# A change to a kernel

A Trainium2 kernel in Tile. Each change is traced through the code before it is run; then its result is given, and at the end why.

## The reference

~~~python
import math
import jax, jax.numpy as jnp
from jax import lax
import numpy as np
D_MODEL = 1024
BATCH = 1
SEQ = 1024
DEPTH = 1
CHUNK = 64
D_MIX = D_MODEL
GM_GROUPS = 8
GM_GROUP_DIM = 64
GM_WIDTH = GM_GROUPS * GM_GROUP_DIM
GM_BLOCK = 128
DN_HEADS = 4
DN_HEAD_DIM = 128
DN_WIDTH = DN_HEADS * DN_HEAD_DIM
DN_CONV = 4
D_IN = 2 * GM_WIDTH + 4 * DN_WIDTH + 2 * DN_HEADS
D_FF = 2816
EPS = 1e-6
kernel_name = "hybrid_gmlp_gated_deltanet_macaron"
def rmsnorm(x, g):
    xf = x.astype(jnp.float32)
    y = xf * lax.rsqrt(jnp.mean(xf * xf, axis=-1, keepdims=True) + EPS)
    return (y * g.astype(jnp.float32)).astype(x.dtype)
def layernorm(x, g, b):
    xf = x.astype(jnp.float32)
    mu = jnp.mean(xf, axis=-1, keepdims=True)
    var = jnp.mean(jnp.square(xf - mu), axis=-1, keepdims=True)
    y = (xf - mu) * lax.rsqrt(var + EPS)
    return (y * g.astype(jnp.float32) + b.astype(jnp.float32)).astype(x.dtype)
def l2norm(x):
    return x * lax.rsqrt(jnp.sum(x * x, axis=-1, keepdims=True) + EPS)
def swiglu(x, w_gate, w_up, w_down):
    return (jax.nn.silu(x @ w_gate) * (x @ w_up)) @ w_down
def chunk_causal_mask(n):
    c = jnp.arange(n) // CHUNK
    return c[None, :] <= c[:, None]
def spatial_gating(u, v, w_s, b_s, ln_g, ln_b):
    B, T, _ = v.shape
    v = layernorm(v, ln_g, ln_b)
    nb = T // GM_BLOCK
    vb = v.reshape(B, nb, GM_BLOCK, GM_GROUPS, GM_GROUP_DIM)
    w = jnp.where(chunk_causal_mask(GM_BLOCK)[None], w_s, 0.0).astype(v.dtype)
    mixed = jnp.einsum('gij,bnjgc->bnigc', w, vb) + b_s.T[:, :, None].astype(v.dtype)
    return u * mixed.reshape(B, T, GM_WIDTH)
def causal_dwconv(x, w):
    K, C = w.shape
    return lax.conv_general_dilated(
        x, w[:, None, :].astype(x.dtype), window_strides=(1,), padding=[(K - 1, 0)],
        dimension_numbers=('NWC', 'WIO', 'NWC'), feature_group_count=C)
def gated_delta_rule(q, k, v, beta, g):
    B, T, H, Dk = q.shape
    Dv = v.shape[-1]
    C = CHUNK
    N = T // C
    scale = Dk ** -0.5
    def to_chunks(t):
        return t.reshape(B, N, C, H, *t.shape[3:]).swapaxes(2, 3)
    q, k, v = to_chunks(q * scale), to_chunks(k), to_chunks(v)
    beta, g = to_chunks(beta), to_chunks(g)
    g = jnp.cumsum(g, axis=-1)
    tri = jnp.tril(jnp.ones((C, C), bool))
    strict = jnp.tril(jnp.ones((C, C), bool), -1)
    decay = jnp.exp(jnp.where(tri, g[..., :, None] - g[..., None, :], -jnp.inf))
    k_beta = k * beta[..., None]
    v_beta = v * beta[..., None]
    L = jnp.where(strict, jnp.einsum('bnhid,bnhjd->bnhij', k_beta, k) * decay, 0.0)
    eye = jnp.eye(C, dtype=L.dtype)
    rhs = jnp.concatenate([v_beta, k_beta * jnp.exp(g)[..., None]], axis=-1)
    sol = lax.linalg.triangular_solve(L + eye, rhs, left_side=True, lower=True,
                                      unit_diagonal=True)
    u_c, w_c = sol[..., :Dv], sol[..., Dv:]
    attn = jnp.where(tri, jnp.einsum('bnhid,bnhjd->bnhij', q, k) * decay, 0.0)
    g_last = g[..., -1]
    k_dec = k * jnp.exp(g_last[..., None] - g)[..., None]
    q_dec = q * jnp.exp(g)[..., None]
    xs = tuple(jnp.moveaxis(t, 1, 0) for t in (q_dec, k_dec, u_c, w_c, attn, g_last))
    def step(S, inp):
        qd, kd, uc, wc, a, gl = inp
        v_new = uc - jnp.einsum('bhcd,bhde->bhce', wc, S)
        o = jnp.einsum('bhcd,bhde->bhce', qd, S) + jnp.einsum('bhij,bhje->bhie', a, v_new)
        S = S * jnp.exp(gl)[..., None, None] + jnp.einsum('bhcd,bhce->bhde', kd, v_new)
        return S, o
    S0 = jnp.zeros((B, H, Dk, Dv), q.dtype)
    _, o = lax.scan(step, S0, xs)
    return jnp.moveaxis(o, 0, 1).swapaxes(2, 3).reshape(B, T, H, Dv)
def setup_inputs(seed: int = 0) -> dict:
    key = jax.random.key(seed)
    ks = jax.random.split(key, 24)
    f32 = jnp.float32
    L = DEPTH
    def nrm(k, shape, scale):
        return jax.random.normal(k, shape, f32) * scale
    def gain(k, shape):
        return 1.0 + 0.05 * jax.random.normal(k, shape, f32)
    dt = jnp.exp(jax.random.uniform(ks[13], (L, DN_HEADS), f32, math.log(1e-3), math.log(1e-1)))
    return {
        "x": jax.random.normal(ks[0], (BATCH, SEQ, D_MODEL), f32),
        "ffn1_norm": gain(ks[1], (L, D_MODEL)),
        "ffn1_w_gate": nrm(ks[2], (L, D_MODEL, D_FF), D_MODEL ** -0.5),
        "ffn1_w_up": nrm(ks[3], (L, D_MODEL, D_FF), D_MODEL ** -0.5),
        "ffn1_w_down": nrm(ks[4], (L, D_FF, D_MODEL), D_FF ** -0.5),
        "mix_norm": gain(ks[5], (L, D_MODEL)),
        "w_in": nrm(ks[6], (L, D_MODEL, D_IN), D_MODEL ** -0.5),
        "gm_ln_g": gain(ks[7], (L, GM_WIDTH)),
        "gm_ln_b": nrm(ks[8], (L, GM_WIDTH), 0.02),
        "gm_w_s": nrm(ks[9], (L, GM_GROUPS, GM_BLOCK, GM_BLOCK), GM_BLOCK ** -0.5),
        "gm_b_s": 1.0 + nrm(ks[10], (L, GM_GROUPS, GM_BLOCK), 0.1),
        "dn_conv_w": nrm(ks[11], (L, DN_CONV, 3 * DN_WIDTH), DN_CONV ** -0.5),
        "dn_a_log": jnp.log(jax.random.uniform(ks[12], (L, DN_HEADS), f32, 1.0, 16.0)),
        "dn_dt_bias": dt + jnp.log(-jnp.expm1(-dt)),
        "dn_norm": gain(ks[14], (L, DN_HEAD_DIM)),
        "w_out": nrm(ks[15], (L, D_MIX, D_MODEL), D_MIX ** -0.5),
        "ffn2_norm": gain(ks[16], (L, D_MODEL)),
        "ffn2_w_gate": nrm(ks[17], (L, D_MODEL, D_FF), D_MODEL ** -0.5),
        "ffn2_w_up": nrm(ks[18], (L, D_MODEL, D_FF), D_MODEL ** -0.5),
        "ffn2_w_down": nrm(ks[19], (L, D_FF, D_MODEL), D_FF ** -0.5),
        "final_norm": gain(ks[20], (D_MODEL,)),
    }
def reference(x, ffn1_norm, ffn1_w_gate, ffn1_w_up, ffn1_w_down, mix_norm, w_in,
              gm_ln_g, gm_ln_b, gm_w_s, gm_b_s, dn_conv_w, dn_a_log, dn_dt_bias, dn_norm,
              w_out, ffn2_norm, ffn2_w_gate, ffn2_w_up, ffn2_w_down, final_norm):
    B, T, _ = x.shape
    split_at = [GM_WIDTH, 2 * GM_WIDTH, 2 * GM_WIDTH + 3 * DN_WIDTH,
                2 * GM_WIDTH + 4 * DN_WIDTH, 2 * GM_WIDTH + 4 * DN_WIDTH + DN_HEADS]
    for l in range(DEPTH):
        x = x + 0.5 * swiglu(rmsnorm(x, ffn1_norm[l]), ffn1_w_gate[l], ffn1_w_up[l], ffn1_w_down[l])
        h = rmsnorm(x, mix_norm[l])
        p = h @ w_in[l]
        u_a, v_a, qkv, z, b_raw, a_raw = jnp.split(p, split_at, axis=-1)
        y_a = spatial_gating(jax.nn.gelu(u_a), jax.nn.gelu(v_a), gm_w_s[l], gm_b_s[l],
                             gm_ln_g[l], gm_ln_b[l])
        qkv = jax.nn.silu(causal_dwconv(qkv, dn_conv_w[l])).astype(jnp.float32)
        q, k, v = jnp.split(qkv, 3, axis=-1)
        q = l2norm(q.reshape(B, T, DN_HEADS, DN_HEAD_DIM))
        k = l2norm(k.reshape(B, T, DN_HEADS, DN_HEAD_DIM))
        v = v.reshape(B, T, DN_HEADS, DN_HEAD_DIM)
        beta = jax.nn.sigmoid(b_raw.astype(jnp.float32))
        g = -jnp.exp(dn_a_log[l].astype(jnp.float32)) * jax.nn.softplus(
            a_raw.astype(jnp.float32) + dn_dt_bias[l].astype(jnp.float32))
        o = gated_delta_rule(q, k, v, beta, g)
        zg = jax.nn.silu(z.astype(jnp.float32)).reshape(B, T, DN_HEADS, DN_HEAD_DIM)
        y_b = (rmsnorm(o, dn_norm[l]) * zg).reshape(B, T, DN_WIDTH).astype(x.dtype)
        x = x + jnp.concatenate([y_a, y_b], axis=-1) @ w_out[l]
        x = x + 0.5 * swiglu(rmsnorm(x, ffn2_norm[l]), ffn2_w_gate[l], ffn2_w_up[l], ffn2_w_down[l])
    return rmsnorm(x, final_norm)
_drawn_inputs = setup_inputs
def setup_inputs(seed=0):
    import zlib
    import numpy as np
    out = dict(_drawn_inputs(seed))
    spreads = {}
    factors = {'gm_ln_g': 3.557, 'gm_ln_b': 8.0, 'dn_norm': 3.428, 'ffn2_norm': 3.485}
    for name, (base, spread) in spreads.items():
        noise = np.random.default_rng([zlib.crc32(name.encode()), seed]).standard_normal(out[name].shape)
        drawn = base * np.exp(spread * noise) if base else spread * noise
        out[name] = __import__('jax').numpy.asarray(drawn.astype(out[name].dtype))
    for name, factor in factors.items():
        out[name] = (out[name] * factor).astype(out[name].dtype)
    return out
~~~

## The kernel

This version passes the check below. Parts that the changes do not touch are left out, as marked.

~~~python
# ... lines 1 to 4 stand in the diff
from concourse import mybir
from concourse._compat import with_exitstack
F32 = mybir.dt.float32
F32R = mybir.dt.float32r
AF = mybir.ActivationFunctionType
ALU = mybir.AluOpType
PSUM = bass.MemoryType.PSUM
DRAM = bass.MemoryType.DRAM
P = 128
T = 1024
D = 1024
KC = 8
NCH = 22
HEADS = 4
EPS = 1e-6
C_ID, C_TRI, C_TSW, C_REM, C_E, C_O, C_ML, C_MA = range(8)
NCONST = 8
@with_exitstack
def block_kernel(ctx: ExitStack, tc, a, out):
    nc = tc.nc
    def pool(stack, name, bufs=1, space=None):
        kw = {} if space is None else {"space": space}
        return stack.enter_context(tc.tile_pool(name=name, bufs=bufs, reuse_waits="tile", **kw))
    cp = pool(ctx, "cp")
    xp = pool(ctx, "xp", 8)
# ... lines 30 to 37 left out
    def mm(*args, **kw):
        nc.tensor.matmul(*args, **kw)
    def mm3(o, lh, ll, rh, rl, first, last, **kw):
        mm(o, lh, rh, start=first, stop=False, **kw)
        mm(o, lh, rl, start=False, stop=False, **kw)
        mm(o, ll, rh, start=False, stop=last, **kw)
    def split(h, l, src):
        nc.scalar.copy(h, src)
        nc.vector.tensor_tensor(l, src, h, op=ALU.subtract)
    def grow(name):
        g = cp.tile([P, D], F32, tag="grow", name="grow")
        nc.scalar.dma_start(g, a[name].to_broadcast([P, D]))
# ... lines 50 to 52 left out
    def rstd_of(src, junk, n):
        ms = sm.tile([P, 1], F32, tag="ms", name="ms", bufs=4)
        nc.scalar.activation(junk, src, AF.Square, accum_out=ms)
        rs = sm.tile([P, 1], F32, tag="rs", name="rs", bufs=4)
        nc.vector.tensor_scalar(rs, ms, 1.0 / n, EPS, op0=ALU.mult, op1=ALU.add)
        rpow(rs, rs, 1)
        return rs
    def normed(xt, g, xn, junk=None):
        rs = rstd_of(xt, xn if junk is None else junk, D)
        nc.vector.scalar_tensor_tensor(xn, xt, rs, g, op0=ALU.mult, op1=ALU.mult)
        return xn
    def act_tile(p=ap, tag="actT", name="actT", dt=F32R, **kw):
        return p.tile([P, 2, 4, 512], dt, tag=tag, name=name, **kw)
    def acts():
        return [[act_tile() for _ in range(2)] for _ in range(2)]
    def transposed(pp, blk):
        ps = bank(*pp)
        for i in range(4):
            nc.tensor.transpose(ps[:, i * P:(i + 1) * P], blk(i), ident)
        return ps.rearrange("p (c n) -> p c n", c=4)
    def to_T(pp, blk, tt, dst):
        sl = slice(tt * P, tt * P + P)
        for q in range(2):
            pv = transposed(pp, lambda i: blk(q * 4 + i))
# ... lines 77 to 122 stand in the diff
            self.put("B22", i, b22, nc.vector)
# ... lines 124 to 133 stand in the diff
        hd = [dr.tile([2, P, T], F32, tag=f"hd{i}", name=f"hd{i}") for i in range(NCH // 2)]
        def gtile(dt, name):
            return gp.tile([P, 2, 512], dt, tag="gsp", name=name, bufs=7)
        def load_gu(c):
            raw = []
            for j in range(2):
                r = gp.tile([P, 2, 512], F32, tag="graw", name="graw", bufs=2)
                nc.sync.dma_start(r, wgu[c][:, j * 1024:(j + 1) * 1024].rearrange("p (s n) -> p s n", s=2))
                raw.append(r)
            a11, a12, a21, a22 = raw[0][:, 0], raw[0][:, 1], raw[1][:, 0], raw[1][:, 1]
            def comb(n, u, v, op):
                f = gp.tile([P, 512], F32, tag="sf", name=n, bufs=3)
                nc.gpsimd.tensor_tensor(f, u, v, op=op)
                return f
            def sp(n, src):
                t = gtile(F32R, "g" + n)
                split(t[:, 0], t[:, 1], src)
                return t.rearrange("p s (k n) -> p s k n", k=4)
            g = {}
            s1 = comb("s1", a21, a22, ALU.add)
            g["B11"] = sp("a11", a11)
            s2 = comb("s2", s1, a11, ALU.subtract)
            g["T2"] = sp("s2", s2)
            g["T1"] = sp("s1", s1)
            s3 = comb("s3", a11, a21, ALU.subtract)
            g["T3"] = sp("s3", s3)
            g["B21"] = sp("a12", a12)
            s4 = comb("s4", a12, s2, ALU.subtract)
            g["B22"] = sp("s4", s4)
            g["T4"] = sp("a22", a22)
            gu_s[c] = g
        def gu(c, pp, sl=slice(0, 512)):
            g = gu_s[c]
            w = sl.stop - sl.start
            pa, pb, pc, pd = (bank(*pp)[:, :w] for _ in range(4))
            def prod(p, n, first, last):
                wt, x = g[n], B[n]
# ... lines 171 to 178 stand in the diff
            prod(pb, "T2", True, True)
            nc.vector.tensor_tensor(p1, pb, p1, op=ALU.add)
            prod(pc, "T1", True, False)
            nc.vector.tensor_tensor(e, pc, p1, op=ALU.add)
            prod(pd, "T3", True, False)
            nc.vector.tensor_tensor(up[:, 1], pd, e, op=ALU.add)
            prod(pa, "B21", False, True)
            nc.scalar.activation(sg[:, 0], pa, AF.Silu)
            prod(pc, "B22", False, True)
            nc.vector.tensor_tensor(sg[:, 1], pc, p1, op=ALU.add)
            nc.scalar.activation(sg[:, 1], sg[:, 1], AF.Silu)
            nc.vector.tensor_tensor(sg[:, 1], sg[:, 1], up[:, 1], op=ALU.mult)
            prod(pd, "T4", False, True)
            nc.vector.tensor_tensor(up[:, 0], pd, p1, op=ALU.add)
            nc.vector.tensor_tensor(sg[:, 0], sg[:, 0], up[:, 0], op=ALU.mult)
# ... lines 194 to 209 stand in the diff
        def load_x(x, pairs, th, dh):
            for i, q in enumerate(pairs):
                ks = slice(2 * i, 2 * i + 2)
                nc.sync.dma_start(x[:, 0, ks], hd[q][:, :, th * 512:th * 512 + 512].rearrange("j p n -> p j n"))
                nc.sync.dma_start(x[:, 1, ks], wd[2 * q:2 * q + 2][:, :, dh * 512:dh * 512 + 512].rearrange("j p n -> p j n"))
        def unit(l, r):
            u = bp.tile([P, 2, 2, 2, 512], F32R, tag="cmb", name="unit", bufs=3)
            for i, s in enumerate((l, r)):
                split(u[:, 0, i], u[:, 1, i], s)
            return u
        def group(p0, m, first, last):
            n = 2 * m
            if m == 1:
                ts = [ap.tile([P, 2, 2, 2, 512], F32, tag="actT", name="hx") for _ in range(2)]
                x1, x2, x3, x4 = ts[0][:, 0], ts[1][:, 1], ts[0][:, 1], ts[1][:, 0]
            else:
# ... lines 226 to 242 stand in the diff
                    tsl = slice(t * P, t * P + P)
                    for j in range(2):
                        mm3(ps[t], u[:, 0, 0, j, tsl], u[:, 1, 0, j, tsl], u[:, 0, 1, j], u[:, 1, 1, j],
                            first and j == 0, last and j == 1, skip_group_check=True)
                    if evac is not None:
                        evac(t, ps[t])
            def to_x(t, f):
                def ev(i, p):
                    xv = xts[t + i][:, f * 512:f * 512 + 512]
                    nc.vector.scalar_tensor_tensor(xv, p, 0.5, xv, op0=ALU.mult, op1=ALU.add)
                return ev
            def to_acc(i, p):
# ... lines 255 to 282 stand in the diff
            ]
            ps = None
            for f, pp, start, stop, ev in plan:
                for kp in range(m):
                    def prep(f=f, kp=kp):
                        return f(kp, slice(2 * kp, 2 * kp + 2))
                    def run(u, pp=pp, kp=kp, start=start, stop=stop, ev=ev):
                        nonlocal ps
                        if start and kp == 0:
                            ps = [bank(*pp) for _ in range(4)]
                        mms(ps, u, start and kp == 0, stop and kp == m - 1, ev if kp == m - 1 else None)
                    yield prep, run
        def pair(q):
            raw = ap.tile([P, 2, 2, T], F32, tag="actT", name="hx")
            nc.sync.dma_start(raw[:, 0], hd[q].rearrange("j p n -> p j n"))
            nc.sync.dma_start(raw[:, 1], wd[2 * q:2 * q + 2].rearrange("j p n -> p j n"))
            def prep(i):
                t = bp.tile([P, 2, 2, T], F32R, tag="cmb", name="unit", bufs=3)
                for j in range(2):
                    split(t[:, 0, j], t[:, 1, j], raw[:, i, j])
                return t
            return prep
        units = chain(group(0, 1, True, False), group(2, 2, False, False), group(6, 2, False, True))
        ahead = []
        for prep, run in units:
            ahead.append((run, prep()))
            if len(ahead) > 2:
                r, u = ahead.pop(0)
                r(u)
        prep = pair(10)
        r, u = ahead.pop(0)
        r(u)
        w = [prep(0)]
        r, u = ahead.pop(0)
# ... lines 317 to 322 stand in the diff
                fs = slice(f * 512, f * 512 + 512)
                p = bank(*X)
                for j in range(2):
# ... lines 326 to 332 stand in the diff
    odram = out.rearrange("o (t p) d -> o t p d", p=P)[0]
    xd = dr.tile([8, P, D], F32, tag="xd", name="xd")
    def load_x(src, ts):
        xs = {}
        for t in ts:
            xs[t] = xp.tile([P, D], F32, tag="x", name="x")
            nc.sync.dma_start(xs[t], src[t])
        return xs
    nc.scalar.dma_start(ident, a["cst"][:, 0:P])
    xs = load_x(xdram, (0, 4))
    g = grow("ffn1_norm")
    xs.update(load_x(xdram, (1, 5, 2, 6, 3, 7)))
    bgd = [dr.tile([P, BL], F32, tag=f"bg{i}", name=f"bg{i}") for i in range(2)]
    with ExitStack() as f1:
        ps = psums(f1, (4, 4))
# ... lines 348 to 364 stand in the diff
                st["hT"] = acts()
# ... lines 366 to 374 stand in the diff
        ps_m, ps_a, ps_s = psums(mid, (3, 3, 2))
        wp = pool(mid, "wp")
        ep = pool(mid, "ep")
        ts = pool(mid, "ts")
        up = pool(mid, "up")
        tl = pool(mid, "tl")
        lv = pool(mid, "lv")
        kp = pool(mid, "kp")
        yblk = middle(tc, nc, a, locals())
    with ExitStack() as f2:
        ps = psums(f2, (4, 4))
# ... lines 386 to 392 stand in the diff
                to_T((ps[1], "ax"), lambda c: yblk(t, c), j, yT[i])
        xs = load_x(xd, chain(*order))
        def w_out(i):
            for ch in range(4):
                ws = []
                for s in range(2):
                    raw = gp.tile([P, 2, 512], F32, tag="graw", name="graw", bufs=2)
                    nc.sync.dma_start(raw, a["wo"][ch][s].rearrange("p (q n) -> p q n", q=2))
                    for q in range(2):
                        w = gp.tile([P, 2, 512], F32R, tag="gsp", name="wo", bufs=7)
                        split(w[:, 0], w[:, 1], raw[:, q])
                        ws.append(w.rearrange("p s (k n) -> p s k n", k=2))
                for j, t in enumerate(order[i]):
                    tsl = slice(j * P, j * P + P)
                    p = bank(ps[0], "mm")[:, :256]
                    for k in range(KC):
                        w, y = ws[k // 2], yT[i][k // 4]
# ... lines 410 to 431 stand in the diff
def diag(d):
    return d[:, :32 * P].rearrange("b (r n) -> b r n", n=P)[:, :, :32]
def middle(tc, nc, a, L):
    ts, up, lv, kp, wp, xp, dr, sm, ep, late = (L[n] for n in ("ts", "up", "lv", "kp", "wp", "xp", "dr", "sm", "ep", "tl"))
    ps_m, ps_a, ps_s = L["ps_m"], L["ps_a"], L["ps_s"]
    bgd = L["bgd"]
    hT, ident = L["hT"], L["ident"]
    bank, mm, mm3, split, rpow = L["bank"], L["mm"], L["mm3"], L["split"], L["rpow"]
    csa = kp.tile([P, NCONST - 1, P], F32, tag="kst", name="csa", bufs=3)
    nc.scalar.dma_start(csa, a["cst"][:, P:].rearrange("p (c n) -> p c n", n=P))
    def K(i):
        return csa[:, i - 1]
    def rows(name, w):
        t = ts.tile([P, w], F32, tag=name, name=name)
        nc.scalar.dma_start(t, a[name].to_broadcast([P, w]))
# ... lines 447 to 452 left out
    def load_w(src):
        raw = wp.tile([P, src.shape[-1]], F32, tag="raw", name="raw", bufs=2)
        nc.sync.dma_start(raw, src)
        s = wp.tile([P, 2, src.shape[-1]], F32R, tag="wk", name="wk", bufs=4)
        split(s[:, 0], s[:, 1], raw)
        return s
    def token_major(srcs, n, evac, act, tiles=range(8)):
        for _ in token_steps(srcs, n, evac, act, tiles):
            pass
    def token_steps(srcs, n, evac, act, tiles=range(8)):
        ws = [load_w(s).rearrange("p s (k n) -> p s k n", k=4) for s in srcs]
        for t in tiles:
            h = act[t // 4]
            tsl = slice((t % 4) * P, (t % 4) * P + P)
            ps = bank(ps_m, "mm")
# ... lines 468 to 471 left out
            yield
    sp = {n: dr.tile([8, P, 512], F32, tag="sp" + n, name="sp" + n) for n in "zvm"}
    def spill(n, ch, func=None):
        def f(t, ps):
            e = ep.tile([P, 256], F32, tag="ev", name="ev", bufs=2)
            if func is None:
                nc.vector.tensor_copy(e, ps[:, :256])
            else:
                nc.scalar.activation(e, ps[:, :256], func)
            nc.sync.dma_start(sp[n][t][:, ch * 256:ch * 256 + 256], e)
# ... lines 482 to 486 left out
    token_major([a["wz0"][0], a["wz0"][1]], 264, ev_z0, hT)
# ... lines 488 to 496 left out
    nc.vector.tensor_tensor(hv(xa), av, dtb.unsqueeze(2).to_broadcast([P, HEADS, 8]), op=ALU.add)
# ... lines 498 to 504 left out
    nc.vector.tensor_tensor(xa, xa, na, op=ALU.add)
    nc.vector.tensor_scalar(xa, xa, -1.0, None, op0=ALU.mult)
    nc.vector.tensor_tensor(hv(xa), hv(xa), alog.unsqueeze(2).to_broadcast([P, HEADS, 8]), op=ALU.mult)
    psg = bank(ps_a, "ax")
    for i, c in enumerate((C_TRI, C_TSW, C_REM, C_E, C_O)):
        mm(psg[:, i * 32:(i + 1) * 32], K(c), xa, start=True, stop=True)
# ... lines 511 to 514 left out
    psr = bank(ps_a, "ax")
# ... lines 516 to 521 left out
    def decay(h):
        el = xp.tile([P, 2, 512], F32, tag="x", name="EL")
        ea = xp.tile([P, 2, 512], F32, tag="x", name="EA")
        for hf in range(2):
            r0 = h * 8 + hf * 4
            grb = lv.tile([P, 512], F32, tag="VT", name="grb", bufs=2)
            nc.sync.dma_start(grb, grd[:, r0 * P:(r0 + 4) * P].to_broadcast([P, 512]))
            lv_, av_ = v4(el[:, hf]), v4(ea[:, hf])
            nc.gpsimd.tensor_tensor(lv_, K(C_ML).unsqueeze(1).to_broadcast([P, 4, P]), v4(grb), op=ALU.subtract)
            nc.gpsimd.tensor_tensor(lv_, lv_, b4(gc[:, r0:r0 + 4]), op=ALU.add)
            nc.scalar.activation(lv_, lv_, AF.Exp)
            for t in range(4):
                nc.vector.scalar_tensor_tensor(av_[:, t], grb[:, tl(t)], gc[:, r0 + t:r0 + t + 1], K(C_MA), op0=ALU.subtract, op1=ALU.add)
# ... lines 535 to 537 left out
    for i in range(2):
        z = late.tile([P, 512], F32, tag=f"L32{i}", name=f"L32{i}")
        nc.gpsimd.memset(z, 0.0)
        L32z.append(z)
# ... lines 542 to 547 left out
    def tl(t):
        return slice(t * P, (t + 1) * P)
    def big(name, bufs=1):
        p = {"VT": lv, "rv": lv, "aT": lv, "u": up}.get(name, late)
        return p.tile([P, 512], F32, tag=name, name=name, bufs=bufs)
    def small(name):
        return sm.tile([P, 4], F32, tag=name, name=name)
    def four(lf, rf, pp=(ps_a, "ax")):
        ps = bank(*pp)
        for t in range(4):
            mm(ps[:, tl(t)], lf(t), rf(t), start=True, stop=True)
        return ps
    def fourT(f):
        ps = bank(ps_a, "ax")
# ... lines 562 to 564 left out
    def proj_conv(blk, dsts):
        w = load_w(a["wqkv"][blk]).rearrange("p s (k n) -> p s k n", k=KC)
        prev = None
        for half in range(2):
            h = hT[half]
            ps = bank(ps_m, "mm")
            for k in range(KC):
                mm3(ps, w[:, 0, k], w[:, 1, k], h[k // 4][:, 0, k % 4], h[k // 4][:, 1, k % 4], k == 0, k == KC - 1)
            pad = ts.tile([P, 515], F32, tag="pad", name="pad", bufs=2)
# ... lines 574 to 578 left out
            nc.scalar.copy(pad[:, 3:515], ps)
            acc = ep.tile([P, 512], F32, tag="acc", name="acc", bufs=2)
            nc.vector.tensor_scalar(acc, pad[:, 0:512], cw[:, blk, 0:1], None, op0=ALU.mult)
            for j in range(1, 4):
                nc.vector.scalar_tensor_tensor(acc, pad[:, j:j + 512], cw[:, blk, j:j + 1], acc, op0=ALU.mult, op1=ALU.add)
            d = dsts[half]
            nc.scalar.activation(d, acc if len(d.shape) == 2 else v4(acc), AF.Silu)
    def sumsq_pow(junk, src, scale, add, name):
        ss = small("ss" + name)
        for t in range(4):
            nc.scalar.activation(junk(t), src(t), AF.Square, accum_out=ss[:, t:t + 1])
        r = small("r" + name)
        nc.vector.tensor_scalar(r, ss, scale, add, op0=ALU.mult, op1=ALU.add)
        rpow(r, r, 4)
        return r
    def keys(h, fill):
        kst = [kp.tile([P, 3, 512], F32, tag="kst", name="kst", bufs=3) for _ in range(2)]
# ... lines 596 to 599 left out
        for _ in range(4):
            next(fill, None)
        for hf in range(2):
            KT, kd, rw = (kst[hf][:, i] for i in range(3))
            cs = slice(h * 8 + hf * 4, h * 8 + hf * 4 + 4)
# ... lines 605 to 618 left out
    def substitute():
        Lb = late.tile([P, 32, 32], F32, tag="XS", name="Lb", bufs=2)
        nc.sync.dma_start(Lb, diag(Ld))
        X = kp.tile([P, 32, 32], F32, tag="kst", name="X", bufs=3)
        nc.scalar.dma_start(X, a["i32"].to_broadcast([P, 1024]).rearrange("p (r c) -> p r c", r=32))
        tb = big("vn", 2)
        for j in range(31):
            n, w = 31 - j, j + 1
            tv = tb[:, :n * w].rearrange("p (n w) -> p n w", w=w)
            nc.vector.tensor_tensor(tv, Lb[:, j + 1:, j:j + 1].to_broadcast([P, n, w]),
                                    X[:, j:j + 1, :w].to_broadcast([P, n, w]), op=ALU.mult)
            nc.vector.tensor_tensor(X[:, j + 1:, :w], X[:, j + 1:, :w], tv, op=ALU.subtract)
        nc.sync.dma_start(diag(bgd[0]), X)
        Z = late.tile([P, 32, 32], F32, tag="XS", name="Zb", bufs=2)
        nc.vector.tensor_copy(Z, X.rearrange("p r c -> p c r"))
        nc.sync.dma_start(diag(bgd[1]), Z)
    def head(h):
        U, WQ, KS, AT, RQ = [], [], [], [], []
        ZZ = []
        for hf in range(2):
            u = h * 2 + hf
            ks = kp.tile([P, 3, 512], F32, tag="kst", name="ks", bufs=3)
            nc.sync.dma_start(ks, kst_d[u].rearrange("p (a n) -> p a n", a=3))
            KS.append(ks)
            XS = late.tile([P, 2, 512], F32, tag="XS", name="XS", bufs=2)
# ... lines 644 to 646 left out
            for c in range(2):
                r = slice(c * 64 + 32, c * 64 + 64)
                q = slice(c * 64, c * 64 + 32)
                nc.sync.dma_start(v4(L32)[r, :, q], full(Ld, u)[r, :, q])
            X32, Z = XS[:, 0], XS[:, 1]
            pp = four(lambda t: L32[:, tl(t)], lambda t: Z[:, tl(t)])
            Pm = big("rv", 2)
            nc.scalar.copy(Pm, pp)
            qp = four(lambda t: X32[:, tl(t)], lambda t: Pm[:, tl(t)])
            nc.vector.tensor_tensor(Z, Z, qp, op=ALU.subtract)
            wq = xp.tile([P, 4, 256], F32, tag="x", name="wq")
            WQ.append(wq)
            wps = four(lambda t: ks[:, 2, tl(t)], lambda t: Z[:, tl(t)])
            wv = wps.rearrange("p (t c n) -> p t c n", t=4, c=2)
            nc.scalar.copy(wq[:, :, 0:64], wv[:, :, 0])
            nc.vector.tensor_copy(wq[:, :, 192:256], wv[:, :, 1])
            ZZ.append(Z)
        VT = [big("VT", 2) for _ in range(2)]
        proj_conv(8 + h, VT)
        proj_conv(h, [w[:, :, 64:192] for w in WQ])
        for hf in range(2):
            cs = slice(h * 8 + hf * 4, h * 8 + hf * 4 + 4)
# ... lines 669 to 671 left out
            up = four(lambda t: ZZ[hf][:, tl(t)], lambda t: rv[:, tl(t)])
            u = big("u", 2)
            nc.scalar.copy(u, up)
            wq, ks = WQ[hf], KS[hf]
            qps = fourT(lambda t: wq[:, t, 64:192])
            rq = sumsq_pow(lambda t: qps[:, tl(t)], lambda t: qps[:, tl(t)], P, P * EPS, "q")
            aps = four(lambda t: ks[:, 0, tl(t)], lambda t: wq[:, t, 64:192])
# ... lines 679 to 684 left out
            if hf == 0:
                oh = xp.tile([P, 8, P], F32, tag="x", name="oh")
                o_h[h] = oh
                S = late.tile([P, P], F32, tag="S", name="S", bufs=2)
                nc.gpsimd.memset(S, 0.0)
            kd = ks[:, 1]
            vn = big("vn", 2)
            ov = oh[:, hf * 4:hf * 4 + 4]
            for t in range(4):
                col = h * 8 + hf * 4 + t
                for c in range(2):
                    me = slice(c * 64, c * 64 + 64)
                    ot = slice(64 - c * 64, 128 - c * 64)
                    ps = bank(ps_s, "sc")
                    mm(ps[:, :P], wq[:, t, c * P:(c + 1) * P], S, start=True, stop=True)
                    nc.vector.tensor_tensor(vn[me, tl(t)], u[me, tl(t)], ps[me, :P], op=ALU.subtract)
                    nc.scalar.activation(ov[me, t], ps[ot, :P], AF.Copy, scale=ex[ot, 1, col:col + 1])
                    ds = bank(ps_s, "sc")
                    mm(ds[:, :P], kd[me, tl(t)], vn[me, tl(t)], start=True, stop=True)
                    Sn = late.tile([P, P], F32, tag="S", name="S", bufs=2)
                    nc.vector.scalar_tensor_tensor(Sn, S, ex[:, 3 + c, col:col + 1], ds[:, :P], op0=ALU.mult, op1=ALU.add)
                    S = Sn
            avp = four(lambda t: aT[:, tl(t)], lambda t: vn[:, tl(t)])
            nc.vector.tensor_tensor(ov, v4(avp), ov, op=ALU.add)
# ... lines 709 to 712 left out
            nc.vector.tensor_scalar(ro, sso, 1.0 / P, EPS, op0=ALU.mult, op1=ALU.add)
# ... lines 714 to 720 left out
    def tm(name, ch, ev):
        w = a[f"w{name}"][ch]
        token_major([w[0], w[1]], 256, ev, hT)
    def gm_consts():
# ... lines 725 to 727 left out
        bs = late.tile([P, 8], F32, tag="bs", name="bs")
        nc.scalar.dma_start(bs, a["gmb"])
        wsT = []
        for i in range(2):
# ... lines 732 to 734 left out
            wsT.append(w)
        return lng, lnb, bs, wsT
    def mix(t, v, gm):
        lng, lnb, bs, wsT = gm
        st = sm.tile([P, 6], F32, tag="bst", name="bst")
        nc.vector.bn_stats(st, v)
        mv = sm.tile([P, 2], F32, tag="bmv", name="bmv")
        nc.vector.bn_aggr(mv, st)
        rs = sm.tile([P, 1], F32, tag="brs", name="brs")
        nc.vector.tensor_scalar(rs, mv[:, 1:2], EPS, None, op0=ALU.add)
        rpow(rs, rs, 1)
        nc.vector.scalar_tensor_tensor(v, v, mv[:, 0:1], lng, op0=ALU.subtract, op1=ALU.mult)
        nc.vector.scalar_tensor_tensor(v, v, rs, lnb, op0=ALU.mult, op1=ALU.add)
    Vt = {}
    def ev_v(gm):
        def f(t, ps):
            if t % 2 == 0:
                Vt[t // 2] = kp.tile([P, 2, 512], F32, tag="kst", name="vm", bufs=3)
                nc.sync.dma_start(Vt[t // 2][:, :, 0:256], sp["v"][t:t + 2, :, 0:256].rearrange("t p n -> p t n"))
            Vs = Vt[t // 2]
            nc.scalar.activation(Vs[:, t % 2, 256:512], ps[:, :256], GELU)
            mix(t, Vs[:, t % 2], gm)
            if t % 2 == 1:
                for gh in range(2):
                    mp = bank(ps_a, "ax")
                    for g in range(4):
                        gg = gh * 4 + g
                        mm(mp[:, tl(g)], gm[3][gh][:, g], Vs[:, :, gg * 64:gg * 64 + 64], start=True, stop=True)
                    nc.vector.tensor_tensor(
                        Vs[:, :, gh * 256:gh * 256 + 256].rearrange("p t (g c) -> p g t c", g=4),
                        mp.rearrange("p (g t c) -> p g t c", g=4, t=2),
                        gm[2][:, gh * 4:gh * 4 + 4].unsqueeze(2).unsqueeze(3).to_broadcast([P, 4, 2, 64]), op=ALU.add)
                nc.sync.dma_start(sp["m"][t - 1:t + 1].rearrange("t p n -> p t n"), Vs)
        return f
    def ev_u(ch):
        def f(t, ps):
            e = ep.tile([P, 256], F32, tag="ev", name="ev", bufs=2)
            nc.scalar.activation(e, ps[:, :256], GELU)
            m = ep.tile([P, 256], F32, tag="acc", name="m", bufs=2)
            d = sp["m"][t][:, ch * 256:ch * 256 + 256]
            nc.sync.dma_start(m, d)
            nc.gpsimd.tensor_tensor(m, m, e, op=ALU.mult)
            nc.sync.dma_start(d, m)
        return f
    def steps(name, ch, ev):
        w = a[f"w{name}"][ch]
        return token_steps([w[0], w[1]], 256, ev, hT)
    fill = chain(token_steps([a["wz1"][0], a["wz1"][1]], 256, spill("z", 1), hT), steps("v", 0, spill("v", 0, GELU)))
# ... lines 783 to 793 left out
    for t in range(0, 8, 2):
        y = xp.tile([P, 2, 512], F32, tag="x", name="ya")
        nc.sync.dma_start(y, sp["m"][t:t + 2].rearrange("t p n -> p t n"))
        ya.append(y)
# ... lines 798 to 817 left out
def _layout(np, x, ffn1_norm, ffn1_w_gate, ffn1_w_up, ffn1_w_down, mix_norm, w_in, gm_ln_g, gm_ln_b, gm_w_s,
# ... lines 819 to 829 left out
    m = dict(
        x=x, ffn1_norm=ffn1_norm, mix_norm=mix_norm, ffn2_norm=ffn2_norm, final_norm=final_norm.reshape(1, D),
        f1gu=gu(ffn1_w_gate, ffn1_w_up), f1wd=ffn1_w_down.reshape(NCH, P, D),
        f2gu=gu(ffn2_w_gate, ffn2_w_up), f2wd=ffn2_w_down.reshape(NCH, P, D),
# ... lines 834 to 845 left out
def kernel(**inputs):
    import numpy as _np
    import concourse.bacc as _bacc
    import concourse.tile as _tile
    from concourse.bass_utils import run_bass_kernel_spmd as _run
# ... lines 851 to 853 left out
    for name, arr in laid.items():
        arrays[f"in_{name}_dram"] = arr
        args[name] = nc.dram_tensor(f"in_{name}_dram", arr.shape, mybir.dt.from_np(arr.dtype), kind="ExternalInput").ap()
# ... lines 857 to 862 left out
~~~

## The check

Each version is built for the chip and then run in the instruction-level simulator with its race detector on. The run must end, and the outputs must be finite and agree with the reference within bounds. A version can fail by a data race, a semaphore race, a deadlock, NaN or inf, wrong values, a read of memory that it has not written, or a refusal by the build. The simulator fills memory that was never written with NaN and refuses most reads of bytes that still belong to an earlier tile. Tile gives a tile its slot at its first write; tiles of one tag take their slots in the order in which the code first writes them, while other ready work may be reordered; a deadlock over slots is found when the kernel is built.

## Change 1, to the kernel above

~~~diff
--- before.py
+++ after.py
@@ -1,4 +1,5 @@
-from itertools import chain
+from functools import partial
+from itertools import chain, zip_longest
 from contextlib import ExitStack
 import concourse.bass as bass
 import concourse.tile as tile
@@ -77,46 +78,50 @@
             nc.scalar.copy(dst[q][:, 0, :, sl], pv)
             nc.vector.tensor_tensor(dst[q][:, 1, :, sl], pv, dst[q][:, 0, :, sl], op=ALU.subtract)
     class Combos:
-        def __init__(self, xts, g, qp, bp, pp):
-            self.xts, self.g, self.qp, self.bp, self.pp, self.B, self.f = xts, g, qp, bp, pp, {}, {}
-        def tile(self, n):
+        def __init__(self, g, qp, bp):
+            self.g, self.qp, self.bp, self.B, self.f = g, qp, bp, {}, {}
+        def put(self, n, i, src, eng):
             if n not in self.B:
                 if n in ("T1", "T3", "B21"):
                     self.B[n] = act_tile(self.bp, "cmb", n, bufs=3)
                 else:
                     self.B[n] = act_tile(name=n)
-            return self.B[n]
-        def put(self, n, i, src, eng):
-            t = self.tile(n)
-            sl = slice(i * P, i * P + P)
-            nc.scalar.copy(t[:, 0, :, sl], src)
-            eng.tensor_tensor(t[:, 1, :, sl], src, t[:, 0, :, sl], op=ALU.subtract)
-        def first(self, i):
-            f = [self.qp.tile([P, 2, 512], F32, tag="post", name="f", bufs=4) for _ in range(2)]
-            b11, t1, b12, t2 = (f[j][:, k].rearrange("p (c n) -> p c n", c=4) for j in range(2) for k in range(2))
-            self.f[i] = b11, t2
-            x1, x2 = (normed(self.xts[i + 4 * j], self.g, self.xts[i + 4 * j], f[j]) for j in range(2))
-            def tr(x, q):
-                return transposed(self.pp, lambda j: x[:, (q * 4 + j) * P:(q * 4 + j + 1) * P])
-            nc.scalar.copy(b11, tr(x1, 0))
-            self.put("B11", i, b11, nc.gpsimd)
-            yield
-            b12p = tr(x2, 0)
-            nc.vector.tensor_tensor(t1, b12p, b11, op=ALU.subtract)
-            nc.scalar.copy(b12, b12p)
-            b22p = tr(x2, 1)
+            t = self.B[n][:, :, :, i * P:i * P + P]
+            nc.scalar.copy(t[:, 0], src)
+            eng.tensor_tensor(t[:, 1], src, t[:, 0], op=ALU.subtract)
+        def first(self, i, pp, xs, xns, late=False):
+            u, v = (self.qp.tile([P, 2, 512], F32, tag="post", name="f", bufs=4) for _ in range(2))
+            for x, xn, junk in zip(xs, xns, (u, v)):
+                normed(x, self.g, xn, junk)
+            def tr(j, q):
+                return transposed(pp, lambda c: xns[j][:, (q * 4 + c) * P:(q * 4 + c + 1) * P])
+            (t3, t1), (t2, t4) = ((f[:, k].rearrange("p (c n) -> p c n", c=4) for k in range(2)) for f in (u, v))
+            b11p = tr(0, 0)
+            nc.scalar.copy(t3, b11p)
+            self.put("B11", i, b11p, nc.vector)
+            yield
+            b12p = tr(1, 0)
+            nc.vector.tensor_tensor(t1, b12p, t3, op=ALU.subtract)
+            b22p = tr(1, 1)
             nc.vector.tensor_tensor(t2, b22p, t1, op=ALU.subtract)
             self.put("T2", i, t2, nc.vector)
             yield
             self.put("T1", i, t1, nc.gpsimd)
             yield
-            nc.vector.tensor_tensor(b12, b22p, b12, op=ALU.subtract)
-            nc.scalar.copy(b11, b22p)
-            self.put("T3", i, b12, nc.gpsimd)
-            yield
-            b21p = tr(x1, 1)
-            nc.vector.tensor_tensor(t2, b21p, t2, op=ALU.subtract)
+            nc.gpsimd.tensor_tensor(t3, t2, t3, op=ALU.subtract)
+            self.put("T3", i, t3, nc.gpsimd)
+            yield
+            b21p = tr(0, 1)
+            nc.vector.tensor_tensor(t4, b21p, t2, op=ALU.subtract)
             self.put("B21", i, b21p, nc.vector)
+            yield
+            if late:
+                nc.scalar.copy(t2, b22p)
+                self.f[i] = t2, t4
+                return
+            self.put("B22", i, b22p, nc.vector)
+            yield
+            self.put("T4", i, t4, nc.gpsimd)
             yield
         def second(self, i):
             b22, t4 = self.f[i]
@@ -124,10 +129,10 @@
             yield
             self.put("T4", i, t4, nc.gpsimd)
             yield
-        def run(self, *parts):
-            for _ in zip(*(chain(*(getattr(self, p)(i) for p in ps)) for i, ps in parts)):
-                pass
-    def ffn(cb, wgu, wd, ps, gp, qp, bp, reload, emit, before={}):
+    def together(*parts):
+        for _ in zip_longest(*parts):
+            pass
+    def ffn(cb, wgu, wd, ps, gp, qp, bp, rest, emit, before={}):
         A, X = (ps[0], "mm"), (ps[1], "ax")
         gu_s = {}
         B = cb.B
@@ -171,8 +176,12 @@
                 for k in range(4):
                     mm3(p, wt[:, 0, k], wt[:, 1, k], x[:, 0, k, sl], x[:, 1, k, sl], first and k == 0, last and k == 3, skip_group_check=True)
             def post(n):
-                return qp.tile([P, 2, 512], F32, tag="post", name=n, bufs=4)[:, :, :w]
-            pe, up, sg = post("pe"), post("up"), post("sg")
+                return qp.tile([P, 2, 512], F32, tag="post", name=n, bufs=4)
+            if w == 512:
+                pe, up, sg = post("pe"), post("up"), post("sg")
+            else:
+                both, sg = post("pe"), post("sg")
+                pe, up, sg = both[:, :, :w], both[:, :, w:], sg[:, :, :w]
             p1, e = pe[:, 0], pe[:, 1]
             prod(pa, "B11", True, False)
             nc.scalar.copy(p1, pa)
@@ -194,16 +203,14 @@
             nc.sync.dma_start(hd[c // 2][c % 2].rearrange("p (b n) -> p b n", b=2)[:, :, sl], sg)
         load_gu(0)
         gu(0, A, slice(0, 256))
-        cb.run((2, ("first", "second")), (3, ("first", "second")))
+        rest(X)
         gu(0, A, slice(256, 512))
-        xts = None
+        xts = {}
         for c in range(1, NCH):
             load_gu(c)
             gu(c, (A, X)[c % 2])
             for f in before.get(c, ()):
-                f()
-            if c == 2:
-                xts = reload()
+                f(xts)
         acc = [gtile(F32, "acc") for _ in range(2)]
         def accu(t):
             return acc[t // 2][:, t % 2]
@@ -226,17 +233,18 @@
                 x1, x3, x4, x2 = (ap.tile([P, 2, 4, 512], F32, tag="actT", name="hx") for _ in range(4))
             k0, k1 = range(p0, p0 + m), range(p0 + m, p0 + 2 * m)
             load_x(x1, k0, 0, 0)
+            load_x(x2, k1, 0, 0)
             load_x(x3, k0, 1, 1)
             load_x(x4, k1, 1, 1)
-            load_x(x2, k1, 0, 0)
-            def sub(o, u, v, op=ALU.subtract):
-                nc.gpsimd.tensor_tensor(o, u, v, op=op)
+            def sub(o, u, v, op=ALU.subtract, eng=nc.gpsimd):
+                eng.tensor_tensor(o, u, v, op=op)
+            other = nc.vector if first else nc.gpsimd
             st = {}
             for kp in range(m):
                 ks = slice(2 * kp, 2 * kp + 2)
                 s1, t1 = gtile(F32, "s1"), gtile(F32, "t1")
                 sub(s1, x3[:, 0, ks], x4[:, 0, ks], ALU.add)
-                sub(t1, x3[:, 1, ks], x1[:, 1, ks])
+                sub(t1, x3[:, 1, ks], x1[:, 1, ks], eng=other)
                 st[kp] = s1, t1
             def mms(ps, u, first, last, evac):
                 for t in range(4):
@@ -255,28 +263,35 @@
                 nc.vector.tensor_tensor(accu(i), p, accu(i), op=ALU.add)
             def new_acc(i, p):
                 nc.scalar.copy(accu(i), p)
+            def fold(t, f, i):
+                xv = xts[t][:, f * 512:f * 512 + 512]
+                nc.gpsimd.tensor_tensor(xv, xv, accu(i), op=ALU.add)
             def end_acc(i, p):
                 to_acc(i, p)
-                for t, f in ((i, 1), (i + 4, 1), (i + 4, 0)):
-                    to_x(t, f)(0, accu(i))
+                nc.scalar.mul(accu(i), accu(i), 0.5)
+                fold(i, 1, i)
+                fold(i + 4, 0, i)
+            def end_x(i, p):
+                to_x(4, 1)(i, p)
+                fold(i + 4, 1, i)
             def p1(kp, ks):
                 u = unit(x1[:, 0, ks], x1[:, 1, ks])
                 s1, t1 = st[kp]
-                sub(x3[:, 0, ks], x1[:, 0, ks], x3[:, 0, ks])
-                sub(x1[:, 0, ks], s1, x1[:, 0, ks])
-                sub(x3[:, 1, ks], x4[:, 1, ks], x3[:, 1, ks])
+                sub(x1[:, 0, ks], s1, x1[:, 0, ks], eng=other)
                 sub(x1[:, 1, ks], x4[:, 1, ks], t1)
                 return u
             def p2(kp, ks):
                 u = unit(x2[:, 0, ks], x2[:, 1, ks])
                 sub(x2[:, 0, ks], x2[:, 0, ks], x1[:, 0, ks])
                 sub(x2[:, 1, ks], x2[:, 1, ks], x1[:, 1, ks])
+                sub(x3[:, 0, ks], x4[:, 0, ks], x1[:, 0, ks])
+                sub(x3[:, 1, ks], x4[:, 1, ks], x3[:, 1, ks])
                 return u
             plan = [
                 (p1, A, True, False, new_acc if first else to_acc),
                 (p2, A, False, True, to_x(0, 0)),
                 (lambda kp, ks: unit(x1[:, 0, ks], x1[:, 1, ks]), X, True, True, end_acc if last else to_acc),
-                (lambda kp, ks: unit(*st[kp]), A, True, False, to_x(4, 1)),
+                (lambda kp, ks: unit(*st[kp]), A, True, False, end_x if last else to_x(4, 1)),
                 (lambda kp, ks: unit(x2[:, 0, ks], x4[:, 1, ks]), A, False, True, to_x(0, 1)),
                 (lambda kp, ks: unit(x3[:, 0, ks], x3[:, 1, ks]), X, True, False, to_x(4, 1)),
                 (lambda kp, ks: unit(x4[:, 0, ks], x2[:, 1, ks]), X, False, True, to_x(4, 0)),
@@ -317,6 +332,7 @@
         r(u)
         w.append(prep(1))
         h, w = w
+        done = [None, None]
         for t in range(8):
             tsl = slice(t * P, t * P + P)
             for f in range(2):
@@ -326,7 +342,13 @@
                     mm3(p, h[:, 0, j, tsl], h[:, 1, j, tsl], w[:, 0, j, fs], w[:, 1, j, fs], j == 0, j == 1)
                 xv = xts[t][:, fs]
                 nc.vector.scalar_tensor_tensor(xv, p, 0.5, xv, op0=ALU.mult, op1=ALU.add)
-            emit(t, xts[t])
+            done.append(emit(t, xts[t]))
+            for f in done[t:t + 1]:
+                if f is not None:
+                    f()
+        for f in done[8:]:
+            if f is not None:
+                f()
     def psums(stack, n):
         return [pool(stack, f"ps{i}", k, PSUM) for i, k in enumerate(n)]
     xdram = a["x"].rearrange("o (t p) d -> o t p d", p=P)[0]
@@ -348,17 +370,19 @@
         gp = pool(f1, "gp")
         qp = pool(f1, "qp")
         bp = pool(f1, "bp")
-        cb = Combos(xs, g, qp, bp, (ps[1], "ax"))
-        cb.run(*((i, ("first", "second")) for i in range(2)))
+        cb = Combos(g, qp, bp)
+        def pair(i, pp):
+            return cb.first(i, pp, (xs[i], xs[i + 4]), (xs[i], xs[i + 4]))
+        together(pair(0, (ps[1], "ax")), pair(1, (ps[0], "mm")))
         st = {}
-        def background(u):
+        def background(u, _):
             zer = gp.tile([P, 512], F32, tag="sf", name="zer", bufs=3)
             nc.gpsimd.memset(zer, 0.0)
             for b in bgd:
                 nc.sync.dma_start(full(b, u), zer.rearrange("p (t n) -> p t n", t=4))
-        def reload1():
+        def after(xts):
             st["gm"] = grow("mix_norm")
-            return load_x(xdram, range(8))
+            xts.update(load_x(xdram, range(8)))
         def to_mid(t, xt):
             nc.sync.dma_start(xd[t], xt)
             if t == 0:
@@ -366,9 +390,12 @@
                 st["xn"] = bp.tile([P, 4, D], F32, tag="cmb", name="xn", bufs=3)
             xn = st["xn"][:, t % 4]
             normed(xt, st["gm"], xn)
-            to_T((ps[1], "ax"), lambda c: xn[:, c * P:(c + 1) * P], t % 4, st["hT"][t // 4])
-        ffn(cb, a["f1gu"], a["f1wd"], ps, gp, qp, bp, reload1, to_mid,
-            {4 + 2 * u: [lambda u=u: background(u)] for u in range(8)})
+            return lambda: to_T((ps[1], "ax"), lambda c: xn[:, c * P:(c + 1) * P], t % 4, st["hT"][t // 4])
+        before = {4 + 2 * u: [partial(background, u)] for u in range(8)}
+        before[2] = [after]
+        def rest1(pp):
+            together(pair(2, pp), pair(3, pp))
+        ffn(cb, a["f1gu"], a["f1wd"], ps, gp, qp, bp, rest1, to_mid, before)
         hT = st["hT"]
     g2 = grow("ffn2_norm")
     with ExitStack() as mid:
@@ -386,7 +413,7 @@
         bp = pool(f2, "bp")
         gp = pool(f2, "gp")
         qp = pool(f2, "qp")
-        order = ((0, 1, 4, 5), (2, 3, 6, 7))
+        order = ((0, 4, 1, 5), (2, 6, 3, 7))
         yT = acts()
         for i in range(2):
             for j, t in enumerate(order[i]):
@@ -410,22 +437,29 @@
                         mm3(p, y[:, 0, k % 4, tsl], y[:, 1, k % 4, tsl], w[:, 0, k % 2], w[:, 1, k % 2], k == 0, k == KC - 1)
                     xv = xs[t][:, ch * 256:ch * 256 + 256]
                     nc.vector.tensor_tensor(xv, xv, p, op=ALU.add)
-            for t in order[i]:
-                nc.sync.dma_start(xd[t], xs[t])
+        cb = Combos(g2, qp, bp)
+        pp = (ps[1], "ax")
         w_out(0)
-        cb = Combos(xs, g2, qp, bp, (ps[1], "ax"))
-        cb.run((0, ("first",)), (1, ("first",)))
+        for t in order[0]:
+            nc.sync.dma_start(xd[t], xs[t])
+        for i in range(2):
+            xi = xs[i], xs[i + 4]
+            together(cb.first(i, pp, xi, xi, True))
         w_out(1)
-        cb.run((0, ("second",)), (1, ("second",)))
+        def pair(i):
+            xn = [xp.tile([P, D], F32, tag="x", name="xn") for _ in range(2)]
+            return cb.first(i, pp, (xs[i], xs[i + 4]), xn)
+        together(cb.second(0), cb.second(1), pair(2))
         st = {}
-        def reload2():
+        def after(xts):
+            xts.update({t: xs[t] for t in order[1]})
+            xts.update(load_x(xd, order[0]))
             st["gf"] = grow("final_norm")
-            return load_x(xd, range(8))
         def fin(t, xt):
             o = gp.tile([P, D], F32, tag="gsp", name="o", bufs=7)
             normed(xt, st["gf"], o)
             nc.sync.dma_start(odram[t], o)
-        ffn(cb, a["f2gu"], a["f2wd"], ps, gp, qp, bp, reload2, fin)
+        ffn(cb, a["f2gu"], a["f2wd"], ps, gp, qp, bp, lambda pp: together(pair(3)), fin, {2: [after]})
 BL = 32 * P + 32
 def full(d, u):
     return d[u * 16:u * 16 + 16].rearrange("(t b) x -> t (b x)", t=4)[:, :P * P].rearrange("t (i n) -> i t n", n=P)
~~~

### Trace

1. Hunks in order.
 - Imports: `partial`, `zip_longest`.
 - `Combos`: two "post" tiles u, v per pair; operands renamed t1 to t4; B22/T4 made inline unless `late`; banks come from `pp`.
 - `run` becomes `together`; `ffn` takes `rest`.
 - `gu`: the half-width call packs pe and up into one "post" tile.
 - `xts` becomes a dict filled by `before[2]`.
 - `group`: loads reordered, some subtractions go to VectorE, x3 updates move to p2, and `fold`/`end_x` are added.
 - Tail: `done` defers emit's transposes by two trips.
 - FFN1: pairs 0/1 on ps[1]/ps[0], pairs 2/3 through `rest1`.
 - FFN2: order (0,4,1,5),(2,6,3,7), "x" tiles for xn, partial reload.

2. PSUM in `first`. One pair opens b11p, b12p, b22p, b21p. In `rest1` two pairs share X, which has 4 banks. First writes are b11p(2), b11p(3), b12p(2), b22p(2), b12p(3), b22p(3), b21p(2), b21p(3). At the end b22p(2), b22p(3), b21p(2), b21p(3) are live, which is 4. Earlier banks have readers that do not depend on later ones, so no cycle forms.

3. Operand legality. `put("B11", i, b11p, nc.vector)`, B21 and B22 read PSUM on VectorE. T1, T3 and T4 go to GpSimd with SBUF sources. `tensor_tensor(t1, b12p, t3)` has one PSUM input. The Trainium skill's PSUM page bars GpSimd from PSUM and allows VectorE one PSUM tensor input; both rules hold.

4. Which bytes do t1 to t4 name? The line is `(t3, t1), (t2, t4) = ((f[:, k].rearrange(...) for k in range(2)) for f in (u, v))`. The outer generator yields two inner generators. Python's nested unpacking first drains the outer one, taking both items and checking exhaustion, and only then unpacks the first inner generator. Each inner body evaluates `f[:, k]` when iterated. Only `range(2)` was evaluated at creation, and `f` is one cell of the outer generator's scope. By then `f` is v. So (t3, t1) = (v[:,0], v[:,1]), and (t2, t4) = (v[:,0], v[:,1]) too. The removed code used one flat generator over `f[j][:, k]` and had no inner closure.

5. Run pair 0 with these aliases.
 - `scalar.copy(t3, b11p)`: v0 = b11. B11 is right.
 - `t1 = b12p - t3`: v1 = b12 - b11.
 - `t2 = b22p - t1`: v0 = b22 - b12 + b11. T2 is right, and b11 is gone.
 - T1 is put from v1 and is right.
 - `gpsimd.tensor_tensor(t3, t2, t3, subtract)`: v0 = v0 - v0 = 0. T3 should be (b22 - b12 + b11) - b11 = b22 - b12, but every element is 0.
 - `t4 = b21p - t2`: t2 is now v0 = 0, so v1 = b21 rather than b21 - T2. T4 is wrong.

6. Could Tile's ordering hide this? Its dependencies follow the bytes accessed, so they enforce exactly this sequence. Every block i from 0 to 3 repeats it, in both FFNs. Under `late`, `scalar.copy(t2, b22p)` restores b22 in v0, but t4 in v1 remains b21.

7. Do the wrong operands matter? `prod(pd, "T3", True, False)` multiplies by x = B["T3"] and feeds `up[:, 1]` through pd. T4 is accumulated into the same pd and feeds `up[:, 0]`. With T3 zero a full product is missing from the up or gate result, and T4 has an error as large as T2. These are leading terms of the product, not rounding.

8. Does anything fail earlier with NaN or an unwritten read? v0 is written by the Square junk and by the copy before reads; v1 is written before T1 reads it. u is only junk output. All values stay finite sums.

9. "post" slots in FFN2: first(0) and first(1) take u0, v0, u1, v1. After both, u0 and u1 have no readers left, so pair(2) gets two free slots while v0 and v1 wait for `second`. The half `gu` takes 2 tiles of 4.

10. "x" slots: eight loads, then xn of pair(2) takes those of xs[0], xs[4], whose last readers are the transposes of first(0). pair(3) takes those of xs[1], xs[5]. At c = 2 four reloads take the xn slots, with xs[2], xs[6], xs[3], xs[7] kept. 4 + 4 = 8. The xd stores precede the in-place norm, and the reload reads what they wrote.

11. "actT" in FFN2: B11 and T2 come after w_out(0) ends yT[0]; B22 and T4 come after w_out(1) ends yT[1]. The bufs count of `ap` is left out, but the order of demand among these four tiles is unchanged.

12. `group`: new x1 = A21 + A22 - A11, and x3 = x4 - x1 = A11 - A21, as before. `end_acc` halves the accumulator before folding into (i,1) and (i+4,0), and `end_x` later folds (i+4,1). The same three destinations get 0.5 of it.

13. Tail: trip t runs done[t], so emit(0)'s closure runs at t = 2, emit(5)'s at t = 7, and emits 6 and 7 afterwards. xn[:,0] is rewritten at t = 4, after its transpose at t = 2. `st["xn"]` is created once, under `t == 0`. No cycle appears.

14. Weighing: the slot, bank and ordering questions close on printed lines, apart from the left-out bufs count of `ap`. One fault stands and holds on every schedule: the late-bound `f` makes t3 alias t2 and t1 alias t4, so T3 is zero and T4 is wrong in both FFNs. The build has no cause in the printed lines to object, and the run should end with finite outputs far from the reference.

Verdict before the run: it gives wrong values (chance of passing: 4 in 100).

### Result

The version gave wrong values.

~~~text
output 0 (1, 1024, 1024): relative error 1.168e+00 (under 2e-2 is asked for); farthest at (0, 573, 71): 2.3674769401550293 for -3.4612481594085693
~~~

## Trying a fix

Steps 4 and 5 found it: both inner generators read `f` after it has become v, so t3 aliases t2 and t1 aliases t4. Zero T3 and wrong T4 account for the finite relative error 1.168e+00, with 2.3674769401550293 for -3.4612481594085693 at (0, 573, 71).

~~~diff
--- before.py
+++ after.py
@@ -96,5 +96,5 @@
             def tr(j, q):
                 return transposed(pp, lambda c: xns[j][:, (q * 4 + c) * P:(q * 4 + c + 1) * P])
-            (t3, t1), (t2, t4) = ((f[:, k].rearrange("p (c n) -> p c n", c=4) for k in range(2)) for f in (u, v))
+            (t3, t1), (t2, t4) = ([f[:, k].rearrange("p (c n) -> p c n", c=4) for k in range(2)] for f in (u, v))
             b11p = tr(0, 0)
             nc.scalar.copy(t3, b11p)
~~~

An inner list is built while `f` still names its tile, so t3, t1 lie in u and t2, t4 in v. Then T3 is b22 - b12 and T4 is b21 - T2. No tile or bank is added; u's slot is now held until T1 and T3 are put, and both puts precede the next demand. The unprinted buffer counts and a fault hidden by the wrong values remain the risk, a small one. Chance of passing: 90 in 100.

The patched version passed the check.

The pass confirms that separate bytes for t3, t1, t2 and t4 cure the fault in the simulator; the patched version was not run on a chip. It gives up no part of the change and adds no wait of its own beyond those that the true data need. The forecast's "both puts precede the next demand" is false where `together` interleaves two pairs: pair 3 asks for its "post" tiles before pair 2 puts T1. Four buffers hold both pairs.

## Why change 1 failed

The rule is Python's, applied to the code: a nested generator looks up its enclosing loop variable when it is iterated, and unpacking into two targets drains the outer generator first. Before the change, one flat generator was consumed while its `j` and `k` were current, and `f` was a list already built. A chip would be harmed as well (not run): the wrong addresses are in the built program.

The trace in hindsight. The forecast before the run was right. Step 4 decided it by finding the late-bound `f`, and step 5 followed the aliases to T3 = 0 and T4 = b21. One phrase in step 7 leaves open what the code decides: "missing from the up or gate result". pd is read only into `up[:, 1]` and `up[:, 0]`; the gate `sg` reads pa and pc, so only up is affected. Step 11 rests on the left-out bufs of `ap`, as it says. The pass of the patched version, with only this line changed, settles for the simulator the doubts about banks, slots and ordering in steps 2 and 9 to 13. It shows nothing about a chip.

To carry over. When a change builds buffer views with nested generators and unpacks them, check which loop variable each inner generator reads when it is finally iterated, then list the bytes behind every name before tracing the arithmetic.
